# A change to a kernel

A Trainium2 kernel in Tile for eight cores. Each change is traced through the code before it is run; then its result is given, and at the end why.

## The inputs

From the reference program:

~~~python
D_MODEL = 1024
BATCH = 1
SEQ = 128
DEPTH = 1
DEC_BATCH = 1
DEC_SEQ = 256
PAST_LEN = 128
GRID_W = 64
N_HEADS = 16
QK_NOPE_DIM = 64
QK_ROPE_DIM = 32
V_DIM = 64
Q_LORA = 384
KV_LORA = 256
ROPE_BASE = 10000.0
Q_BLOCK = 128
ATTN_SCALE = 1.0 / math.sqrt(QK_NOPE_DIM + QK_ROPE_DIM)
CONV_C = D_MODEL
CONV_K = 31
CONV_PAD = CONV_K // 2
N_EXPERTS = 64
TOP_K = 8
N_GROUPS = 8
TOPK_GROUPS = 4
EXPERT_FF = 256
ROUTED_SCALE = 2.5
EPS = 1e-6
N_MOD = 6
IN_COLS = Q_LORA + KV_LORA + QK_ROPE_DIM + 2 * CONV_C + 2 * D_MODEL
SPLITS = [Q_LORA, Q_LORA + KV_LORA, Q_LORA + KV_LORA + QK_ROPE_DIM,
          Q_LORA + KV_LORA + QK_ROPE_DIM + 2 * CONV_C]
kernel_name = "hybrid_mla_conformer_moe_dit_step"
_drawn_inputs = setup_float32
def setup_float32(seed: int = 0) -> dict:
    key = jax.random.key(0)
    ks = iter(jax.random.split(key, 40))
    def nrm(shape, scale=1.0):
        return jax.random.normal(next(ks), shape, jnp.float32) * scale
    def gain(shape):
        return 1.0 + 0.05 * jax.random.normal(next(ks), shape, jnp.float32)
    L, D = DEPTH, D_MODEL
    return {
        'x_prompt': nrm((BATCH, SEQ, D)),
        'x_sample': nrm((DEC_BATCH, DEC_SEQ, D)),
        'cache_ckv': nrm((DEC_BATCH, L, PAST_LEN, KV_LORA)),
        'cache_krope': nrm((DEC_BATCH, L, PAST_LEN, QK_ROPE_DIM)),
        'c': nrm((DEC_BATCH, D)),
        'c_ctx': nrm((D,)),
        'mod_w': nrm((L, D, N_MOD * D), 0.5 * D ** -0.5),
        'mod_b': nrm((L, N_MOD * D), 0.02),
        'norm1_g': gain((L, D)),
        'w_in': nrm((L, D, IN_COLS), D ** -0.5),
        'q_norm_g': gain((L, Q_LORA)),
        'w_uq': nrm((L, Q_LORA, N_HEADS * (QK_NOPE_DIM + QK_ROPE_DIM)), Q_LORA ** -0.5),
        'kv_norm_g': gain((L, KV_LORA)),
        'w_ukv': nrm((L, KV_LORA, N_HEADS * (QK_NOPE_DIM + V_DIM)), KV_LORA ** -0.5),
        'w_o_attn': nrm((L, N_HEADS * V_DIM, D), (N_HEADS * V_DIM) ** -0.5),
        'conv_w': nrm((L, CONV_K, CONV_C), CONV_K ** -0.5),
        'conv_b': nrm((L, CONV_C), 0.02),
        'conv_ln_g': gain((L, CONV_C)),
        'conv_ln_b': nrm((L, CONV_C), 0.02),
        'w_pw2': nrm((L, CONV_C, D), CONV_C ** -0.5),
        'w_out': nrm((L, D, D), D ** -0.5),
        'norm2_g': gain((L, D)),
        'router_w': nrm((L, D, N_EXPERTS), D ** -0.5),
        'router_bias': nrm((L, N_EXPERTS), 0.01),
        'exp_w_gate': nrm((L, N_EXPERTS, D, EXPERT_FF), D ** -0.5),
        'exp_w_up': nrm((L, N_EXPERTS, D, EXPERT_FF), D ** -0.5),
        'exp_w_down': nrm((L, N_EXPERTS, EXPERT_FF, D), EXPERT_FF ** -0.5),
        'sh_w_gate': nrm((L, D, EXPERT_FF), D ** -0.5),
        'sh_w_up': nrm((L, D, EXPERT_FF), D ** -0.5),
        'sh_w_down': nrm((L, EXPERT_FF, D), EXPERT_FF ** -0.5),
        'final_g': gain((D,)),
    }
def setup_float32(seed=0):
    import zlib
    import numpy as np
    out = dict(_drawn_inputs(seed))
    spreads = {}
    factors = {'cache_ckv': 3.012,
     'cache_krope': 4.772,
     'q_norm_g': 8.0,
     'conv_b': 4.098,
     'conv_ln_g': 2.872,
     'conv_ln_b': 4.268}
    for name, (base, spread) in spreads.items():
        noise = np.random.default_rng([zlib.crc32(name.encode()), seed]).standard_normal(out[name].shape)
        drawn = base * np.exp(spread * noise) if base else spread * noise
        out[name] = __import__('jax').numpy.asarray(drawn.astype(out[name].dtype))
    for name, factor in factors.items():
        out[name] = (out[name] * factor).astype(out[name].dtype)
    return out
def setup_inputs():
    return {k: jnp.asarray(v).astype(jnp.bfloat16) for k, v in setup_float32(0).items()}
~~~

## The kernel

This version passes the check below. Parts that the changes do not touch are left out, as marked.

~~~python
import numpy as np
import concourse.bass as bass
from concourse import mybir
ACT = mybir.ActivationFunctionType
ALU = mybir.AluOpType
AX = mybir.AxisListType
BF = mybir.dt.bfloat16
F32 = mybir.dt.float32
H16 = mybir.dt.float16
A8 = ("core_a", "core_b", "hbm")
D = 1024
EPS = 1e-6
ATTN_SCALE = 1.0 / float(np.sqrt(96.0))
GROUPS = [list(range(8))]
CAP = 128
NPASS = 3
def input_shard_spec():
    return {
        "x_prompt": (None, A8, None),
        "x_sample": (None, A8, None),
        "c": (None, A8),
        "c_ctx": (A8,),
        "mod_w": (None, A8, None),
        "w_uq": (None, None, A8),
        "w_ukv": (None, None, A8),
        "conv_w": (None, None, A8),
        "conv_b": (None, A8),
        "exp_w_gate": (None, A8, None, None),
        "exp_w_up": (None, A8, None, None),
        "exp_w_down": (None, A8, None, None),
    }
def _rope_tables():
    pos = np.arange(256)
    inv = 10000.0 ** (-np.arange(8, dtype=np.float32) / 8.0)
    ang = np.stack([(pos // 64)[:, None] * inv, (pos % 64)[:, None] * inv], axis=1)
    cs = np.repeat(np.cos(ang)[:, :, None, :], 2, axis=2).reshape(256, 32).T
    sn = np.repeat(np.sin(ang)[:, :, None, :], 2, axis=2).reshape(256, 32).T
    return np.ascontiguousarray(np.stack([cs, sn], axis=1).astype(np.float32))
def _cst():
    i = np.arange(128)
    tri = (i[:, None] <= i[None, :]).astype(np.float16)
    one = np.ones((128, 128), np.float16)
    iota = np.broadcast_to(np.where(i < CAP, i + 1, 9999).astype(np.float16), (128, 128))
    return np.ascontiguousarray(np.concatenate([tri, one, iota], axis=1))
def kernel(tc, ins, outs):
    nc = tc.nc
    V, S, P, PE = nc.vector, nc.scalar, nc.gpsimd, nc.tensor
# ... lines 48 to 52 left out
    ADD_DEP = mybir.DependencyInfo(mybir.DependencyClass.Sync, mybir.DependencyReason.DATA)
    ET = mybir.EngineType
    with tc.sbuf_pool(name="sb", bufs=1) as sb:
        trunk_psum = tc.psum_pool(name="psum", bufs=8)
        pp = trunk_psum.__enter__()
        def T(name, shape, dt=H16, **k):
            return sb.tile(shape, dt, name=name, **k)
        cnt = [0]
        def PS(shape, dt=F32):
            cnt[0] += 1
            return pp.tile(shape, dt, name=f"ps{cnt[0]}", tag="ps")
        gate = [None]
        def load(out, in_):
            i = nc.sync.dma_start(out=out, in_=in_)
            if gate[0] is not None:
                tc.add_manual_dep(i.ins, gate[0].ins.name, ADD_DEP, reason="dma window")
            return i
        def kp(x):
            return x.rearrange("(k p) f -> p k f", p=128)
        every_mod1 = T("every_mod1", [128, 8, 48], F32)
        every_mod2 = T("every_mod2", [128, 8, 96])
        every_h = T("every_h", [128, 8, 8 * 48])
        every_lat = T("every_lat", [128, 8, 6 * 48])
# ... lines 76 to 78 left out
        every_h2 = T("every_h2", [128, 3, 1024])
        every_rt = T("every_rt", [128, 3, 8])
        every_y = [T(f"every_y{i}", [128, 8, 4 * 48]) for i in range(2)]
        shared = [every_mod1, every_mod2, every_h, every_lat, every_z, every_g, every_a, every_h2, every_rt] + every_y
        with tc.manual_schedule(engines={ET.SP, ET.Pool, ET.DVE, ET.Activation, ET.PE}), tc.collective(replica_groups=GROUPS, shared_outs=[t[:] for t in shared], sems=len(shared) + 1) as cc:
            semof = {id(t): s for t, s in zip(shared + ["out"], cc.sems)}
            out_sem = cc.sems[len(shared)]
            def gather(dst, src, pat="R p f -> S p R f"):
                inc = cc.remote_dma_broadcast_einops(dst[:], src, remote_sem=semof[id(dst)], repeat=pat)
                cc.wait_inc(semof[id(dst)], inc, acquire=[dst[:]])
            def a2a(dst, src, pat="R p S f -> S p R f"):
                inc = cc.remote_dma_broadcast_einops(dst[:], src, remote_sem=semof[id(dst)], rearrange=pat)
                cc.wait_inc(semof[id(dst)], inc, acquire=[dst[:]])
            c3 = T("c3", [128, 2], BF)
            load(c3[:, 0:1], ins["c_ctx"][:].rearrange("(d a) -> d a", a=1))
# ... lines 94 to 120 left out
            NR = r0 + 31
# ... lines 122 to 133 left out
            def load_wc(i):
                load(wc[:, :, i, :], kp(w_in[:, bass.ds(pid * 128 + (672, 1696, 2720, 3744)[i], 128)]))
# ... lines 136 to 143 left out
            def b3(m):
                return m.unsqueeze(3).broadcast_to([128, m.shape[1], 3, 16])
            def v3(t):
                return t.rearrange("p k (t j) -> p k t j", t=3)
# ... lines 148 to 179 left out
            qo = [0]
            def Q(shape, dt=H16):
                n = int(np.prod(shape))
                v = qslab[:, qo[0]:qo[0] + n]
                qo[0] += n
                v = v if dt == BF else v.bitcast(dt)
                return v.rearrange("p (a b) -> p a b", a=shape[0]) if len(shape) == 2 else v.rearrange("p (a b c) -> p a b c", a=shape[0], b=shape[1])
# ... lines 187 to 211 left out
            def vc(nm):
                a, b = col[nm]
                return vec[:, a:b]
# ... lines 215 to 274 left out
            def ld_cols(t, name, c, n):
                load(t[:, :, c:c + n], kp(ins[name][0][:, c:c + n]))
# ... lines 277 to 284 left out
            def conv_in(i):
                p = PS([128, 8, 48])
                for k in range(8):
                    PE.matmul(p[:], lhsT=wc[:, k, i, :], rhs=Hk[:, k], start=(k == 0), stop=(k == 7))
                if i == 1:
                    S.activation(out=tg[:], in_=p[:], func=ACT.Tanh, scale=0.5)
                elif i == 0:
                    V.scalar_tensor_tensor(out=zp[:, 15:143].rearrange("p (r j) -> p r j", r=8), in0=tg[:, :, 0:16], scalar=1.0, in1=p[:, :, 0:16], op0=ALU.add, op1=ALU.mult)
                    V.scalar_tensor_tensor(out=zp[:, 158:414].rearrange("p (r j) -> p r j", r=8), in0=tg[:, :, 16:48], scalar=1.0, in1=p[:, :, 16:48], op0=ALU.add, op1=ALU.mult)
                else:
                    S.activation(out=gth[:, i - 2], in_=p[:], func=ACT.Tanh, scale=0.5)
                    gate[0] = V.tensor_scalar(out=gt[:, :, i - 2, :], in0=gth[:, i - 2], scalar1=0.5, scalar2=0.5, op0=ALU.mult, op1=ALU.add)
# ... lines 297 to 345 left out
            def ld_gu(t, e):
                load(t[:, 0], kp(ins["exp_w_gate"][0, e]))
                load(t[:, 1], kp(ins["exp_w_up"][0, e]))
                wg.append(t[:, 0])
                wu.append(t[:, 1])
            def seq(t):
                return (t[:, 0:128].rearrange("p (r j) -> p r j", r=8), t[:, 128:384].rearrange("p (r j) -> p r j", r=8))
# ... lines 353 to 415 left out
            def scores(h):
                for qt in range(3):
                    nk, ko = (1, 0) if qt == 0 else (3, 128)
                    psx[h, qt] = PS([128, 384])
                    PE.matmul(psx[h, qt][:, 0:nk * 128], lhsT=qT[h][0:96, qt * 128:(qt + 1) * 128], rhs=kT[h][0:96, ko:ko + nk * 128], start=True, stop=True)
            def maxes(h):
                for qt in range(3):
                    nk = 1 if qt == 0 else 3
                    V.reduce_max(out=mx[:, h, qt:qt + 1], in_=psx[h, qt][:, 0:nk * 128], axis=AX.X, negate=True)
            def max_rows(h):
                pmr = PS([128, 384], H16)
                for qt in range(3):
                    PE.transpose(pmr[96:97, qt * 128:(qt + 1) * 128], mx[:, h, qt:qt + 1], idh[:])
                V.tensor_copy(qT[h][96:97, :], pmr[96:97, :])
            pTs = [aslab[:, 3072 + 768 * h:3840 + 768 * h].rearrange("p (a b) -> p a b", a=3) for h in range(2)]
            def probs(h):
                pss = PS([128, 2, 256])
                for i in range(2):
                    PE.matmul(pss[:, i, :], lhsT=kT[h][:, 128 + i * 128:256 + i * 128], rhs=qT[h][:, 128:384], start=True, stop=True)
                S.activation(out=pTs[h][:, 0:2, :], in_=pss[:], func=ACT.Exp)
                ps2 = PS([128, 384])
                PE.matmul(ps2[:, 0:256], lhsT=kT[h][:, 384:512], rhs=qT[h][:, 128:384], start=True, stop=True)
                PE.matmul(ps2[:, 256:384], lhsT=kT[h][:, 0:128], rhs=qT[h][:, 0:128], start=True, stop=True)
                pl = aslab[:, 4608 + 384 * h:4992 + 384 * h]
                S.activation(out=pl, in_=ps2[:], func=ACT.Exp)
                return pl
# ... lines 442 to 444 left out
            def values(h, pl):
                po = PS([128, 3, 66])
                for t in range(2):
                    for i in range(3):
                        pr = pTs[h][:, i, t * 128:t * 128 + 128] if i < 2 else pl[:, t * 128:t * 128 + 128]
                        PE.matmul(po[:, 1 + t, 0:65], lhsT=pr, rhs=vv[h][:, 1 + i, 0:65], start=(i == 0), stop=(i == 2))
                PE.matmul(po[:, 0, 0:65], lhsT=pl[:, 256:384], rhs=vv[h][:, 0, 0:65], start=True, stop=True)
                V.reciprocal(rs[:, h], po[:, :, 64:65])
                V.tensor_tensor(out=atq[:, :, 64 * h:64 * h + 64], in0=po[:, :, 0:64], in1=rs[:, h].broadcast_to([128, 3, 64]), op=ALU.mult)
# ... lines 454 to 502 left out
            load(cst[:], cst_d[:, :])
            tri, one1, iota1 = cst[:, 0:128], cst[:, 128:256], cst[:, 256:384]
            shw = T("shw", [128, 6144], BF, tag="sh12")
            shg = shw[:, 0:2048].rearrange("p (k f) -> p k f", k=8)
            shu = shw[:, 2048:4096].rearrange("p (k f) -> p k f", k=8)
# ... lines 508 to 512 left out
            load(wgu0[:, 0], kp(ins["exp_w_gate"][0, 0]))
            zt = T("zt", [128, 8, 48], F32, tag="tf", bufs=5)
            S.activation(out=zt[:], in_=zn[:], func=ACT.Tanh)
            pre = T("pre", [128, 4], F32)
            S.activation(out=pre[:, 0:1], in_=zt[:, 0, 0:1], func=ACT.Sqrt, scale=0.0, bias=eps[:])
            za = T("za", [128, 8, 48], tag="tb", bufs=5)
            V.scalar_tensor_tensor(out=za[:], in0=zt[:], scalar=1.0, in1=zn[:], op0=ALU.add, op1=ALU.mult)
            HS = [slice(0, 4), slice(4, 8)]
            def project(w, x, h):
                p = PS([128, 4, 48])
                for b in range(4):
                    for k in range(8):
                        PE.matmul(p[:, b, :], lhsT=w[:, k, (4 * h + b) * 128:(4 * h + b + 1) * 128], rhs=x[:, k, :], start=(k == 0), stop=(k == 7))
                return p
            pco = [project(wp, za, h) for h in range(2)]
            ckg = T("ckg", [128, 2, 128])
            a = col["kv_norm_g"][0]
            for k in range(2):
                P.tensor_scalar(out=ckg[:, k, :], in0=cks[:, k, 0:128], scalar1=vec[:, a + k:a + k + 1], scalar2=None, op0=ALU.mult)
            krp = T("krp", [96, 128])
            P.tensor_copy(krp[:].rearrange("p (r j) -> p r j", r=8), Lk[0:96, 5, :, 0:16])
            mod2 = T("mod2", [128, 32, 3], F32)
            V.tensor_reduce(out=mod2[:].rearrange("p a b -> p (a b)"), in_=every_mod2[:].rearrange("p r f -> p f r"), axis=AX.X, op=ALU.add)
            A2 = T("A2", [128, 8, 3], F32)
            V.tensor_tensor(out=A2[:], in0=mod2[:, 16:24, :], in1=vc("norm2_g").unsqueeze(2).broadcast_to([128, 8, 3]), op=ALU.mult)
            g1m, s2m, g2m = mod2[:, 0:8, :], mod2[:, 8:16, :], mod2[:, 24:32, :]
            def gates(i, h):
                return every_g[:, 4 * h:4 * h + 4, :].rearrange("p (b i) (s j) -> p i b s j", i=2, s=2)[:, i]
            def pairs(x):
                return x.rearrange("p (b s) j -> p b s j", s=2)
            mixc = T("mixc", [128, 8, 48], F32, tag="rp")
            for h in range(2):
                V.tensor_tensor(out=pairs(mixc[:, HS[h]]), in0=pairs(pco[h][:]), in1=gates(1, h), op=ALU.mult)
            s2x = T("s2x", [128, 8, 48], tag="tb", bufs=5)
            P.tensor_copy(v3(s2x[:]), b3(s2m))
            s2o = T("s2o", [48, 1024], tag="t2", bufs=3)
            rsh = T("rsh", [48, 64], F32)
            def shift_terms():
                ps2 = PS([48, 8, 128], H16)
                for k in range(8):
                    PE.transpose(ps2[:, k, :], s2x[:, k, :], idh[:])
                S.copy(s2o[:], ps2[:].rearrange("p a b -> p (a b)"))
                prs = PS([48, 64])
                for k in range(8):
                    PE.matmul(prs[:], lhsT=s2x[:, k, :], rhs=rw[:, k, :], start=(k == 0), stop=(k == 7))
                S.copy(rsh[:], prs[:])
# ... lines 559 to 595 left out
            inc = cc.remote_dma_broadcast_einops(every_h2[:], h2o[:], remote_sem=semof[id(every_h2)], repeat="R (t j) d -> S (R j) t d", sizes={"j": 16})
            cc.wait_inc(semof[id(every_h2)], inc, acquire=[every_h2[:]])
            V.tensor_scalar(out=scr[:], in0=scr[:], scalar1=0.5, scalar2=0.5, op0=ALU.mult, op1=ALU.add)
            slc = T("slc", [48, 8, 8], F32)
# ... lines 600 to 620 left out
            inc = cc.remote_dma_broadcast_einops(every_rt[:], gat[:], remote_sem=semof[id(every_rt)], rearrange="R (t j) (S e) -> S (R j) t e", sizes={"j": 16, "e": 8})
            cc.wait_inc(semof[id(every_rt)], inc, acquire=[every_rt[:]])
            ph2t = PS([128, 8, 48], H16)
            for k in range(8):
# ... lines 625 to 664 left out
            wd1 = T("wd1", [128, 4, 2, 1024], BF, tag="wp")
            wd = [wd0[:, e] for e in range(4)] + [wd1[:, e] for e in range(4)]
            def ld_d(e):
                load(wd[e], kp(ins["exp_w_down"][0, e]))
            ld_d(0)
            nc.sync.dma_start(out=outs[2][0, 0], in_=cko[:, 0:256])
# ... lines 671 to 676 left out
            for e in (4, 6):
                t = T(f"wgu{e}", [128, 2, 2, 8, 256], BF, tag="wo" if e == 4 else "wt")
                for i in range(2):
                    ld_gu(t[:, i], e + i)
                    ld_d(e + i)
            psq = tc.psum_pool(name="psum_moe", bufs=1)
            mp = psq.__enter__()
            gub = [mp.tile([128, 4, 128], F32, name=f"gub{i}") for i in range(2)]
            xb = [mp.tile([128, 4, 128], F32, name=f"xb{i}") for i in range(2)]
            for t in gub + xb:
                S.activation(out=t[:], in_=ones[:].unsqueeze(1).broadcast_to([128, 4, 128]), func=ACT.Copy, scale=0.0)
            def MP(shape, dt=F32):
                cnt[0] += 1
                return mp.tile(shape, dt, name=f"mp{cnt[0]}", tag="mp", bufs=4)
            psl = T("psl", [128, 6144], BF, tag="h12")
            oh = psl[:, 0:3072].rearrange("p (t e s) -> p t e s", t=3, e=8)
            ohT = psl[:, 3072:6144].rearrange("p (e c) -> p e c", e=8)
            yT = T("yT", [128, 2, 8, 4, 48], tag="q6")
            M = T("M", [128, 3, 8])
            V.tensor_scalar(out=M[:], in0=every_rt[:], scalar1=0.0, scalar2=None, op0=ALU.is_gt)
            pcn = MP([128, 8])
            for t in range(3):
                PE.matmul(pcn[:], lhsT=one1, rhs=M[:, t, :], start=(t == 0), stop=(t == 2))
            ppos = MP([128, 3, 8])
            for t in range(3):
                for u in range(t):
                    PE.matmul(ppos[:, t, :], lhsT=one1, rhs=M[:, u, :], start=(u == 0), stop=False)
                PE.matmul(ppos[:, t, :], lhsT=tri, rhs=M[:, t, :], start=(t == 0), stop=True)
            I32 = mybir.dt.int32
            rank = T("rank", [128, 3, 8], F32)
            V.tensor_tensor(out=rank[:], in0=ppos[:], in1=M[:], op=ALU.mult)
            num = T("num", [1, 10], I32)
            V.tensor_scalar(out=num[:, 0:8], in0=pcn[0:1, :], scalar1=float(CAP), scalar2=1.0, op0=ALU.min, op1=ALU.max)
            gsl = T("gsl", [128, 8], F32)
            shp = [PE.shape_register(e) for e in range(8)]
            shx = PE.shape_register(8)
            yX = [T(f"yX{i}", [128, 2, 384], BF, tag="tf", bufs=5) for i in range(4)]
            for t in yX:
                P.memset(t[:], 0.0)
            yh = every_h[:].rearrange("p r f -> p (r f)")
            ye = [None] * 6 + [yh[:, 0:1024], yh[:, 1024:2048]]
            def one_hot(dst, rk):
                for t in range(3):
                    V.tensor_scalar(out=dst[:, t, :], in0=iota1, scalar1=rk[:, t:t + 1], scalar2=None, op0=ALU.is_equal)
            def experts(tag):
                xe = [None] * 8
                hid = [None] * 8
                def gather_x(e):
                    xe[e] = sb.tile([128, 8, 128], BF, name=f"xe{tag}{e}", tag="xe", bufs=2)
                    for h in range(2):
                        for b in range(4):
                            for t in range(3):
                                PE.matmul(xb[h][:, b, :].shape_from_register(shp[e]), lhsT=every_h2[:, t, (4 * h + b) * 128:(4 * h + b + 1) * 128], rhs=oh[:, t, e, :].shape_from_register(shp[e]), start=(t == 0), stop=(t == 2))
                        (V.tensor_copy if h else S.copy)(xe[e][:, 4 * h:4 * h + 4, :], xb[h][:])
                def gate_up(e):
                    pgs = MP([128, 1])
                    for t in range(3):
                        PE.matmul(pgs[:], lhsT=oh[:, t, e, :], rhs=every_rt[:, t, e:e + 1], start=(t == 0), stop=(t == 2))
                    V.tensor_copy(gsl[:, e:e + 1], pgs[:])
                    pgu = gub[e % 2]
                    for i in range(4):
                        w = (wg if i < 2 else wu)[e]
                        f = i % 2
                        for k in range(8):
                            PE.matmul(pgu[:, i, :].shape_from_register(shp[e]), lhsT=w[:, k, f * 128:(f + 1) * 128], rhs=xe[e][:, k, :].shape_from_register(shp[e]), start=(k == 0), stop=(k == 7))
                    sg = sb.tile([128, 2, 128], H16, name=f"sg{tag}{e}", tag="sg", bufs=2)
                    S.activation(out=sg[:], in_=pgu[:, 0:2, :], func=ACT.Silu)
                    hid[e] = sb.tile([128, 2, 128], H16, name=f"hid{tag}{e}", tag="hid", bufs=2)
                    V.tensor_tensor(out=hid[e][:], in0=sg[:], in1=pgu[:, 2:4, :], op=ALU.mult)
                    pot = MP([128, 3, 128], BF)
                    for t in range(3):
                        PE.transpose(pot[:, t, :], oh[:, t, e, :], ident[:])
                    S.copy(ohT[:, e, :], pot[:].rearrange("p t c -> p (t c)"))
                def down(e):
                    for h in range(2):
                        py = MP([128, 512])
                        for f in range(2):
                            PE.matmul(py[:], lhsT=hid[e][:, f, :], rhs=wd[e][:, f, 512 * h:512 * h + 512], start=(f == 0), stop=(f == 1))
                        if h:
                            V.tensor_scalar(out=ye[e][:, 512:1024], in0=py[:], scalar1=gsl[:, e:e + 1], scalar2=None, op0=ALU.mult)
                        else:
                            S.activation(out=ye[e][:, 0:512], in_=py[:], func=ACT.Copy, scale=gsl[:, e:e + 1])
                gather_x(0)
                for e in range(8):
                    if e < 7:
                        gather_x(e + 1)
                    if e == 0:
                        ysl = T("ysl", [128, 6, 1024], tag="sh12")
                        ye[0:6] = [ysl[:, i, :] for i in range(6)]
                    if 0 < e < 6:
                        one_hot(oh[:, :, e + 2, :], rank[:, :, e + 2])
                    gate_up(e)
                    if e > 0:
                        down(e - 1)
                down(7)
            def combine(pc, b, extra):
                for e in range(8):
                    PE.matmul(pc, lhsT=ye[e][:, b * 128:(b + 1) * 128], rhs=ohT[:, e, :], start=(e == 0), stop=(e == 7))
                    if extra and e == 0:
                        PE.matmul(pc.shape_from_register(shx), lhsT=ident[:], rhs=yX[b // 2][:, b % 2, :].shape_from_register(shx), start=False, stop=False)
            cmax = T("cmax", [1, 1], F32)
            V.reduce_max(out=cmax[:], in_=pcn[0:1, :], axis=AX.X)
            V.tensor_scalar(out=num[:, 9:10], in0=cmax[:], scalar1=float(CAP), scalar2=None, op0=ALU.is_gt)
            V.tensor_scalar(out=num[:, 8:9], in0=num[:, 9:10], scalar1=383.0, scalar2=1.0, op0=ALU.mult, op1=ALU.add)
            one_hot(oh[:, :, 0, :], rank[:, :, 0])
            _, cnts = nc.values_load_multi_w_load_instructions(num[0:1, 0:9], engines=[ET.PE], min_val=1, max_val=384, skip_runtime_bounds_check_because="the counts are clamped to [1, CAP] and the extent is 1 or 384")
            more = nc.values_load(num[0:1, 9:10], min_val=0, max_val=1)
            for q in range(2):
                PE.move_shape(shp[4 * q:4 * q + 4], [[(1, cnts[4 * q + i])] for i in range(4)])
            PE.move_shape([shx], [[(1, cnts[8])]])
            rkx = T("rkx", [128, (NPASS - 1) * 8, 3], F32)
            gex = T("gex", [128, 3], H16)
            ohx = T("ohx", [128, 3, 128], BF, tag="tb", bufs=5)
            xex = sb.tile([128, 8, 128], BF, name="xex", tag="xe", bufs=2)
            sgx = sb.tile([128, 2, 128], H16, name="sgx", tag="sg", bufs=2)
            hidx = sb.tile([128, 2, 128], H16, name="hidx", tag="hid", bufs=2)
            wgx, wux, wdx = wg[7], wu[7], wd[7]
            def ld_x(dst, src):
                nc.sync.dma_start(out=dst, in_=src)
            with tc.If(more > 0, preferred_fallthrough_block=True, label="overflow"):
                for p in range(1, NPASS):
                    V.tensor_scalar(out=rkx[:, (p - 1) * 8:p * 8, :], in0=rank[:].rearrange("p t e -> p e t"), scalar1=-float(CAP * p), scalar2=None, op0=ALU.add)
                with tc.For_i(0, 8, 1) as ex:
                    ld_x(wgx, ins["exp_w_gate"][0, bass.ds(ex, 1)].rearrange("a (k p) f -> p (a k) f", p=128))
                    ld_x(wux, ins["exp_w_up"][0, bass.ds(ex, 1)].rearrange("a (k p) f -> p (a k) f", p=128))
                    ld_x(wdx, ins["exp_w_down"][0, bass.ds(ex, 1)].rearrange("a (k p) f -> p (a k) f", p=128))
                    V.tensor_copy(gex[:], every_rt[:, :, bass.ds(ex, 1)].rearrange("p t a -> p (t a)"))
                    with tc.For_i(0, NPASS - 1, 1) as px:
                        for t in range(3):
                            V.tensor_scalar(out=ohx[:, t, :], in0=iota1, scalar1=rkx[:, bass.ds(px * 8 + ex, 1), t], scalar2=None, op0=ALU.is_equal)
                        for b in range(8):
                            for t in range(3):
                                PE.matmul(xb[b // 4][:, b % 4, :], lhsT=every_h2[:, t, b * 128:(b + 1) * 128], rhs=ohx[:, t, :], start=(t == 0), stop=(t == 2))
                        S.copy(xex[:, 0:4, :], xb[0][:])
                        V.tensor_copy(xex[:, 4:8, :], xb[1][:])
                        for t in range(3):
                            PE.matmul(gub[1][:, 3, 0:1], lhsT=ohx[:, t, :], rhs=gex[:, t:t + 1], start=(t == 0), stop=(t == 2))
                        V.tensor_copy(gsl[:, 7:8], gub[1][:, 3, 0:1])
                        for i in range(4):
                            for k in range(8):
                                PE.matmul(gub[0][:, i, :], lhsT=(wgx if i < 2 else wux)[:, k, (i % 2) * 128:(i % 2) * 128 + 128], rhs=xex[:, k, :], start=(k == 0), stop=(k == 7))
                        S.activation(out=sgx[:], in_=gub[0][:, 0:2, :], func=ACT.Silu)
                        V.tensor_tensor(out=hidx[:], in0=sgx[:], in1=gub[0][:, 2:4, :], op=ALU.mult)
                        potx = gub[1][:].rearrange("p a b -> p (a b)")[:, 0:192].bitcast(BF).rearrange("p (a b) -> p a b", a=3)
                        for t in range(3):
                            PE.transpose(potx[:, t, :], ohx[:, t, :], ident[:])
                        S.copy(ohT[:, 7, :], potx.rearrange("p a b -> p (a b)"))
                        for h in range(2):
                            for f in range(2):
                                PE.matmul(xb[h][:].rearrange("p a b -> p (a b)"), lhsT=hidx[:, f, :], rhs=wdx[:, f, 512 * h:512 * h + 512], start=(f == 0), stop=(f == 1))
                            V.tensor_scalar(out=ye[7][:, 512 * h:512 * h + 512], in0=xb[h][:].rearrange("p a b -> p (a b)"), scalar1=gsl[:, 7:8], scalar2=None, op0=ALU.mult)
                        for b in range(8):
                            pcx = gub[b % 2][:].rearrange("p a b -> p (a b)")[:, 0:384]
                            PE.matmul(pcx, lhsT=ye[7][:, b * 128:(b + 1) * 128], rhs=ohT[:, 7, :], start=True, stop=True)
                            yx = yX[b // 2][:, b % 2, :]
                            V.tensor_tensor(out=yx, in0=yx, in1=pcx, op=ALU.add)
                ld_x(wgx, kp(ins["exp_w_gate"][0, 7]))
                ld_x(wux, kp(ins["exp_w_up"][0, 7]))
                ld_x(wdx, kp(ins["exp_w_down"][0, 7]))
            for e in (1, 2):
                one_hot(oh[:, :, e, :], rank[:, :, e])
            experts("m")
            S.activation(out=pre[:, 2:3], in_=gsl[:, 7:8], func=ACT.Sqrt, scale=0.0, bias=eps[:])
            for b in range(8):
                pc = MP([128, 3, 8, 16])
                combine(pc[:].rearrange("p t r j -> p (t r j)"), b, True)
                yv = yT[:, b // 4, :, b % 4, :].rearrange("p r (t j) -> p t r j", t=3)
                S.activation(out=yv[:, 0], in_=pc[:, 0], func=ACT.Copy, scale=g2m[:, b, 0:1])
                V.tensor_scalar(out=yv[:, 1:3], in0=pc[:, 1:3], scalar1=g2m[:, b, 1:2], scalar2=None, op0=ALU.mult)
                if b % 4 == 3:
                    a2a(every_y[b // 4], yT[:, b // 4].rearrange("p s b j -> p s (b j)"))
# ... lines 848 to 852 left out
            gdg = T("gdg", [128, 8, 128], tag="rp")
            P.affine_select(out=gdg[:], in_=fg16[:].unsqueeze(2).broadcast_to([128, 8, 128]), pattern=[[0, 8], [-1, 128]], compare_op=ALU.is_equal, fill=0.0, base=0, channel_multiplier=1)
            x3 = T("x3", [128, 8, 48], tag="tb", bufs=5)
            q3 = T("q3", [128, 8, 48], BF, tag="tb", bufs=5)
            pst3 = pp.tile([48, 1], F32, name="pst3")
            pyo = [pp.tile([48, 4, 128], F32, name=f"pyo{h}") for h in range(2)]
            for h in range(2):
                hs = slice(4 * h, 4 * h + 4)
                psy = pp.tile([128, 4, 48], F32, name=f"psy{h}")
                for r in range(8):
                    PE.matmul(psy[:].rearrange("p b j -> p (b j)"), lhsT=idh[:], rhs=every_y[h][:, r, :], start=(r == 0), stop=(r == 7))
                V.tensor_tensor(out=x3[:, hs, :], in0=psy[:], in1=x2s[:, hs, :], op=ALU.add)
                S.activation(out=q3[:, hs, :], in_=x3[:, hs, :], func=ACT.Square)
                for b in range(4):
                    PE.matmul(pyo[h][:, b, :], lhsT=x3[:, 4 * h + b, :], rhs=gdg[:, 4 * h + b, :], start=True, stop=True)
            for k in range(8):
                PE.matmul(pst3[:], lhsT=q3[:, k, :], rhs=ones[:, 0:1], start=(k == 0), stop=(k == 7))
# ... lines 870 to 884 left out
~~~

## The check

Each version is built for the chip and then run in the instruction-level simulator with its race detector on. The run must end, and the outputs must be finite and agree with the reference within bounds. A version can fail by a data race, a semaphore race, a deadlock, NaN or inf, wrong values, a read of memory that it has not written, or a refusal by the build. The simulator fills memory that was never written with NaN and refuses most reads of bytes that still belong to an earlier tile. Tile gives a tile its slot at its first write; tiles of one tag take their slots in the order in which the code first writes them, while other ready work may be reordered; a deadlock over slots is found when the kernel is built.

## Change 1, to the kernel above

~~~diff
--- before.py
+++ after.py
@@ -14,6 +14,8 @@
 GROUPS = [list(range(8))]
 CAP = 128
 NPASS = 3
+KB = 3
+REG = 128 * KB
 def input_shard_spec():
     return {
         "x_prompt": (None, A8, None),
@@ -525,6 +527,11 @@
                         PE.matmul(p[:, b, :], lhsT=w[:, k, (4 * h + b) * 128:(4 * h + b + 1) * 128], rhs=x[:, k, :], start=(k == 0), stop=(k == 7))
                 return p
             pco = [project(wp, za, h) for h in range(2)]
+            psl = T("psl", [128, 6144], tag="h12")
+            ohT = psl[:, 0:768 * KB].rearrange("p (k c) -> p k c", k=2 * KB)
+            goh = [psl[:, 2304 + 1536 * q:3840 + 1536 * q].rearrange("p (t s) -> p t s", t=3) for q in range(2)]
+            for q in range(2):
+                P.memset(goh[q], 0.0)
             ckg = T("ckg", [128, 2, 128])
             a = col["kv_norm_g"][0]
             for k in range(2):
@@ -683,109 +690,69 @@
             mp = psq.__enter__()
             gub = [mp.tile([128, 4, 128], F32, name=f"gub{i}") for i in range(2)]
             xb = [mp.tile([128, 4, 128], F32, name=f"xb{i}") for i in range(2)]
-            for t in gub + xb:
+            yb = [mp.tile([128, 4, 128], F32, name=f"yb{i}") for i in range(2)]
+            for t in xb + gub + yb:
                 S.activation(out=t[:], in_=ones[:].unsqueeze(1).broadcast_to([128, 4, 128]), func=ACT.Copy, scale=0.0)
             def MP(shape, dt=F32):
                 cnt[0] += 1
-                return mp.tile(shape, dt, name=f"mp{cnt[0]}", tag="mp", bufs=4)
-            psl = T("psl", [128, 6144], BF, tag="h12")
-            oh = psl[:, 0:3072].rearrange("p (t e s) -> p t e s", t=3, e=8)
-            ohT = psl[:, 3072:6144].rearrange("p (e c) -> p e c", e=8)
+                return mp.tile(shape, dt, name=f"mp{cnt[0]}", tag="mp", bufs=2)
             yT = T("yT", [128, 2, 8, 4, 48], tag="q6")
             M = T("M", [128, 3, 8])
             V.tensor_scalar(out=M[:], in0=every_rt[:], scalar1=0.0, scalar2=None, op0=ALU.is_gt)
-            pcn = MP([128, 8])
+            rtf = T("rtf", [128, 3, 8], F32)
+            V.tensor_copy(rtf[:], every_rt[:])
+            pcn = MP([128, 24])
+            pcm = pcn[:, 8:18].rearrange("p (q i) -> p q i", q=2)
             for t in range(3):
-                PE.matmul(pcn[:], lhsT=one1, rhs=M[:, t, :], start=(t == 0), stop=(t == 2))
+                PE.matmul(pcn[:, 0:8], lhsT=one1, rhs=M[:, t, :], start=(t == 0), stop=(t == 2))
             ppos = MP([128, 3, 8])
             for t in range(3):
                 for u in range(t):
                     PE.matmul(ppos[:, t, :], lhsT=one1, rhs=M[:, u, :], start=(u == 0), stop=False)
                 PE.matmul(ppos[:, t, :], lhsT=tri, rhs=M[:, t, :], start=(t == 0), stop=True)
+            for q in range(2):
+                for i in range(1, 5):
+                    for t in range(3):
+                        for u in range(i):
+                            PE.matmul(pcm[:, q, i:i + 1], lhsT=one1, rhs=M[:, t, 4 * q + u:4 * q + u + 1], start=(t == 0 and u == 0), stop=(t == 2 and u == i - 1))
             I32 = mybir.dt.int32
             rank = T("rank", [128, 3, 8], F32)
             V.tensor_tensor(out=rank[:], in0=ppos[:], in1=M[:], op=ALU.mult)
-            num = T("num", [1, 10], I32)
-            V.tensor_scalar(out=num[:, 0:8], in0=pcn[0:1, :], scalar1=float(CAP), scalar2=1.0, op0=ALU.min, op1=ALU.max)
-            gsl = T("gsl", [128, 8], F32)
+            num = T("num", [1, 20], I32)
+            V.tensor_scalar(out=num[:, 0:8], in0=pcn[0:1, 0:8], scalar1=float(CAP), scalar2=1.0, op0=ALU.min, op1=ALU.max)
             shp = [PE.shape_register(e) for e in range(8)]
-            shx = PE.shape_register(8)
-            yX = [T(f"yX{i}", [128, 2, 384], BF, tag="tf", bufs=5) for i in range(4)]
+            shx = [PE.shape_register(8 + q) for q in range(2)]
+            yX = [T(f"yX{i}", [128, 2, 384], tag="tf", bufs=5) for i in range(4)]
             for t in yX:
                 P.memset(t[:], 0.0)
-            yh = every_h[:].rearrange("p r f -> p (r f)")
-            ye = [None] * 6 + [yh[:, 0:1024], yh[:, 1024:2048]]
-            def one_hot(dst, rk):
+            ysl = T("ysl", [128, 6, 1024], tag="sh12")
+            YT = [t[:].rearrange("p r f -> p (r f)")[:, 0:2048].rearrange("p (b s) -> p b s", b=4) for t in (every_h, every_lat)]
+            ohr = [None] * 8
+            def one_hot(e):
+                ohr[e] = T(f"ohr{e}", [128, 3, 128], BF, tag="tb", bufs=5)
                 for t in range(3):
-                    V.tensor_scalar(out=dst[:, t, :], in0=iota1, scalar1=rk[:, t:t + 1], scalar2=None, op0=ALU.is_equal)
-            def experts(tag):
-                xe = [None] * 8
-                hid = [None] * 8
-                def gather_x(e):
-                    xe[e] = sb.tile([128, 8, 128], BF, name=f"xe{tag}{e}", tag="xe", bufs=2)
-                    for h in range(2):
-                        for b in range(4):
-                            for t in range(3):
-                                PE.matmul(xb[h][:, b, :].shape_from_register(shp[e]), lhsT=every_h2[:, t, (4 * h + b) * 128:(4 * h + b + 1) * 128], rhs=oh[:, t, e, :].shape_from_register(shp[e]), start=(t == 0), stop=(t == 2))
-                        (V.tensor_copy if h else S.copy)(xe[e][:, 4 * h:4 * h + 4, :], xb[h][:])
-                def gate_up(e):
-                    pgs = MP([128, 1])
-                    for t in range(3):
-                        PE.matmul(pgs[:], lhsT=oh[:, t, e, :], rhs=every_rt[:, t, e:e + 1], start=(t == 0), stop=(t == 2))
-                    V.tensor_copy(gsl[:, e:e + 1], pgs[:])
-                    pgu = gub[e % 2]
-                    for i in range(4):
-                        w = (wg if i < 2 else wu)[e]
-                        f = i % 2
-                        for k in range(8):
-                            PE.matmul(pgu[:, i, :].shape_from_register(shp[e]), lhsT=w[:, k, f * 128:(f + 1) * 128], rhs=xe[e][:, k, :].shape_from_register(shp[e]), start=(k == 0), stop=(k == 7))
-                    sg = sb.tile([128, 2, 128], H16, name=f"sg{tag}{e}", tag="sg", bufs=2)
-                    S.activation(out=sg[:], in_=pgu[:, 0:2, :], func=ACT.Silu)
-                    hid[e] = sb.tile([128, 2, 128], H16, name=f"hid{tag}{e}", tag="hid", bufs=2)
-                    V.tensor_tensor(out=hid[e][:], in0=sg[:], in1=pgu[:, 2:4, :], op=ALU.mult)
-                    pot = MP([128, 3, 128], BF)
-                    for t in range(3):
-                        PE.transpose(pot[:, t, :], oh[:, t, e, :], ident[:])
-                    S.copy(ohT[:, e, :], pot[:].rearrange("p t c -> p (t c)"))
-                def down(e):
-                    for h in range(2):
-                        py = MP([128, 512])
-                        for f in range(2):
-                            PE.matmul(py[:], lhsT=hid[e][:, f, :], rhs=wd[e][:, f, 512 * h:512 * h + 512], start=(f == 0), stop=(f == 1))
-                        if h:
-                            V.tensor_scalar(out=ye[e][:, 512:1024], in0=py[:], scalar1=gsl[:, e:e + 1], scalar2=None, op0=ALU.mult)
-                        else:
-                            S.activation(out=ye[e][:, 0:512], in_=py[:], func=ACT.Copy, scale=gsl[:, e:e + 1])
-                gather_x(0)
-                for e in range(8):
-                    if e < 7:
-                        gather_x(e + 1)
-                    if e == 0:
-                        ysl = T("ysl", [128, 6, 1024], tag="sh12")
-                        ye[0:6] = [ysl[:, i, :] for i in range(6)]
-                    if 0 < e < 6:
-                        one_hot(oh[:, :, e + 2, :], rank[:, :, e + 2])
-                    gate_up(e)
-                    if e > 0:
-                        down(e - 1)
-                down(7)
-            def combine(pc, b, extra):
-                for e in range(8):
-                    PE.matmul(pc, lhsT=ye[e][:, b * 128:(b + 1) * 128], rhs=ohT[:, e, :], start=(e == 0), stop=(e == 7))
-                    if extra and e == 0:
-                        PE.matmul(pc.shape_from_register(shx), lhsT=ident[:], rhs=yX[b // 2][:, b % 2, :].shape_from_register(shx), start=False, stop=False)
-            cmax = T("cmax", [1, 1], F32)
-            V.reduce_max(out=cmax[:], in_=pcn[0:1, :], axis=AX.X)
-            V.tensor_scalar(out=num[:, 9:10], in0=cmax[:], scalar1=float(CAP), scalar2=None, op0=ALU.is_gt)
-            V.tensor_scalar(out=num[:, 8:9], in0=num[:, 9:10], scalar1=383.0, scalar2=1.0, op0=ALU.mult, op1=ALU.add)
-            one_hot(oh[:, :, 0, :], rank[:, :, 0])
-            _, cnts = nc.values_load_multi_w_load_instructions(num[0:1, 0:9], engines=[ET.PE], min_val=1, max_val=384, skip_runtime_bounds_check_because="the counts are clamped to [1, CAP] and the extent is 1 or 384")
-            more = nc.values_load(num[0:1, 9:10], min_val=0, max_val=1)
+                    V.tensor_scalar(out=ohr[e][:, t, :], in0=iota1, scalar1=rank[:, t, e:e + 1], scalar2=None, op0=ALU.is_equal)
+            V.tensor_scalar(out=num[:, 8:18].rearrange("p (q i) -> p q i", q=2)[:, :, 1:5], in0=pcm[0:1, :, 1:5], scalar1=float(REG), scalar2=None, op0=ALU.min)
+            ext = T("ext", [1, 2], F32)
+            V.tensor_scalar(out=ext[:], in0=pcm[0:1, :, 4], scalar1=256.0, scalar2=383.0, op0=ALU.is_gt, op1=ALU.mult)
+            cmax = T("cmax", [1, 2], F32)
+            V.reduce_max(out=cmax[:, 0:1], in_=pcn[0:1, 0:8], axis=AX.X)
+            V.reduce_max(out=cmax[:, 1:2], in_=pcm[0:1, :, 4], axis=AX.X)
+            V.tensor_scalar(out=num[:, 8:9], in0=ext[:, 0:1], scalar1=1.0, scalar2=None, op0=ALU.add)
+            V.tensor_scalar(out=num[:, 13:14], in0=ext[:, 1:2], scalar1=1.0, scalar2=None, op0=ALU.add)
+            V.tensor_scalar(out=cmax[:, 1:2], in0=cmax[:, 1:2], scalar1=float(CAP - REG), scalar2=cmax[:, 0:1], op0=ALU.add, op1=ALU.max)
+            V.tensor_scalar(out=num[:, 18:19], in0=cmax[:, 1:2], scalar1=float(CAP), scalar2=None, op0=ALU.is_gt)
+            one_hot(0)
+            _, cnts = nc.values_load_multi_w_load_instructions(num[0:1, 0:8], engines=[ET.PE], min_val=1, max_val=128, skip_runtime_bounds_check_because="the counts are clamped to [1, CAP]")
+            _, exts = nc.values_load_multi_w_load_instructions(num[0:1, 8:14], engines=[ET.PE], min_val=0, max_val=384, skip_runtime_bounds_check_because="the extents are 1 or 384 and the offsets are clamped to REG")
+            more = nc.values_load(num[0:1, 18:19], min_val=0, max_val=1)
             for q in range(2):
                 PE.move_shape(shp[4 * q:4 * q + 4], [[(1, cnts[4 * q + i])] for i in range(4)])
-            PE.move_shape([shx], [[(1, cnts[8])]])
-            rkx = T("rkx", [128, (NPASS - 1) * 8, 3], F32)
+            PE.move_shape(shx, [[(1, exts[0])], [(1, exts[5])]])
+            offf = T("offf", [128, 8], F32)
+            rkx = T("rkx", [128, NPASS * 8, 3], F32)
             gex = T("gex", [128, 3], H16)
+            gsx = T("gsx", [128, 1], F32)
             ohx = T("ohx", [128, 3, 128], BF, tag="tb", bufs=5)
             xex = sb.tile([128, 8, 128], BF, name="xex", tag="xe", bufs=2)
             sgx = sb.tile([128, 2, 128], H16, name="sgx", tag="sg", bufs=2)
@@ -794,14 +761,22 @@
             def ld_x(dst, src):
                 nc.sync.dma_start(out=dst, in_=src)
             with tc.If(more > 0, preferred_fallthrough_block=True, label="overflow"):
-                for p in range(1, NPASS):
-                    V.tensor_scalar(out=rkx[:, (p - 1) * 8:p * 8, :], in0=rank[:].rearrange("p t e -> p e t"), scalar1=-float(CAP * p), scalar2=None, op0=ALU.add)
+                oq = offf[:].rearrange("p (q i) -> p q i", q=2)
+                V.memset(oq[:, :, 0:1], 0.0)
+                V.tensor_copy(oq[:, :, 1:4], pcm[:, :, 1:4])
+                V.tensor_scalar(out=offf[:], in0=offf[:], scalar1=float(REG), scalar2=-1.0, op0=ALU.min, op1=ALU.mult)
+                V.tensor_scalar(out=offf[:], in0=offf[:], scalar1=float(REG), scalar2=float(CAP), op0=ALU.add, op1=ALU.min)
+                for p in range(NPASS):
+                    for t in range(3):
+                        V.tensor_tensor(out=rkx[:, p * 8:p * 8 + 8, t], in0=rank[:, t, :], in1=offf[:], op=ALU.subtract)
+                    if p:
+                        V.tensor_scalar(out=rkx[:, p * 8:p * 8 + 8, :], in0=rkx[:, p * 8:p * 8 + 8, :], scalar1=-float(CAP * p), scalar2=None, op0=ALU.add)
                 with tc.For_i(0, 8, 1) as ex:
                     ld_x(wgx, ins["exp_w_gate"][0, bass.ds(ex, 1)].rearrange("a (k p) f -> p (a k) f", p=128))
                     ld_x(wux, ins["exp_w_up"][0, bass.ds(ex, 1)].rearrange("a (k p) f -> p (a k) f", p=128))
                     ld_x(wdx, ins["exp_w_down"][0, bass.ds(ex, 1)].rearrange("a (k p) f -> p (a k) f", p=128))
                     V.tensor_copy(gex[:], every_rt[:, :, bass.ds(ex, 1)].rearrange("p t a -> p (t a)"))
-                    with tc.For_i(0, NPASS - 1, 1) as px:
+                    with tc.For_i(0, NPASS, 1) as px:
                         for t in range(3):
                             V.tensor_scalar(out=ohx[:, t, :], in0=iota1, scalar1=rkx[:, bass.ds(px * 8 + ex, 1), t], scalar2=None, op0=ALU.is_equal)
                         for b in range(8):
@@ -811,7 +786,7 @@
                         V.tensor_copy(xex[:, 4:8, :], xb[1][:])
                         for t in range(3):
                             PE.matmul(gub[1][:, 3, 0:1], lhsT=ohx[:, t, :], rhs=gex[:, t:t + 1], start=(t == 0), stop=(t == 2))
-                        V.tensor_copy(gsl[:, 7:8], gub[1][:, 3, 0:1])
+                        V.tensor_copy(gsx[:], gub[1][:, 3, 0:1])
                         for i in range(4):
                             for k in range(8):
                                 PE.matmul(gub[0][:, i, :], lhsT=(wgx if i < 2 else wux)[:, k, (i % 2) * 128:(i % 2) * 128 + 128], rhs=xex[:, k, :], start=(k == 0), stop=(k == 7))
@@ -820,26 +795,103 @@
                         potx = gub[1][:].rearrange("p a b -> p (a b)")[:, 0:192].bitcast(BF).rearrange("p (a b) -> p a b", a=3)
                         for t in range(3):
                             PE.transpose(potx[:, t, :], ohx[:, t, :], ident[:])
-                        S.copy(ohT[:, 7, :], potx.rearrange("p a b -> p (a b)"))
+                        S.copy(ohT[:, 0, :], potx.rearrange("p a b -> p (a b)"))
                         for h in range(2):
                             for f in range(2):
                                 PE.matmul(xb[h][:].rearrange("p a b -> p (a b)"), lhsT=hidx[:, f, :], rhs=wdx[:, f, 512 * h:512 * h + 512], start=(f == 0), stop=(f == 1))
-                            V.tensor_scalar(out=ye[7][:, 512 * h:512 * h + 512], in0=xb[h][:].rearrange("p a b -> p (a b)"), scalar1=gsl[:, 7:8], scalar2=None, op0=ALU.mult)
+                            V.tensor_scalar(out=ysl[:, 0, 512 * h:512 * h + 512], in0=xb[h][:].rearrange("p a b -> p (a b)"), scalar1=gsx[:], scalar2=None, op0=ALU.mult)
                         for b in range(8):
                             pcx = gub[b % 2][:].rearrange("p a b -> p (a b)")[:, 0:384]
-                            PE.matmul(pcx, lhsT=ye[7][:, b * 128:(b + 1) * 128], rhs=ohT[:, 7, :], start=True, stop=True)
+                            PE.matmul(pcx, lhsT=ysl[:, 0, b * 128:(b + 1) * 128], rhs=ohT[:, 0, :], start=True, stop=True)
                             yx = yX[b // 2][:, b % 2, :]
                             V.tensor_tensor(out=yx, in0=yx, in1=pcx, op=ALU.add)
                 ld_x(wgx, kp(ins["exp_w_gate"][0, 7]))
                 ld_x(wux, kp(ins["exp_w_up"][0, 7]))
                 ld_x(wdx, kp(ins["exp_w_down"][0, 7]))
-            for e in (1, 2):
-                one_hot(oh[:, :, e, :], rank[:, :, e])
-            experts("m")
-            S.activation(out=pre[:, 2:3], in_=gsl[:, 7:8], func=ACT.Sqrt, scale=0.0, bias=eps[:])
+            one_hot(1)
+            one_hot(2)
+            _, offs = nc.values_load_multi_w_load_instructions(num[0:1, 9:17], engines=[ET.DVE, ET.Activation], min_val=0, max_val=384, skip_runtime_bounds_check_because="the offsets are clamped to REG")
+            def window(e):
+                i = e % 4
+                return slice(0, 128) if i == 0 else bass.ds(offs[(e // 4) * 5 + i - 1], 128)
+            xe = [None] * 8
+            hid = [None] * 8
+            def gather_x(e):
+                xe[e] = sb.tile([128, 8, 128], BF, name=f"xe{e}", tag="xe", bufs=2)
+                for h in range(2):
+                    for b in range(4):
+                        for t in range(3):
+                            PE.matmul(xb[h][:, b, :].shape_from_register(shp[e]), lhsT=every_h2[:, t, (4 * h + b) * 128:(4 * h + b + 1) * 128], rhs=ohr[e][:, t, :].shape_from_register(shp[e]), start=(t == 0), stop=(t == 2))
+                    (V.tensor_copy if h else S.copy)(xe[e][:, 4 * h:4 * h + 4, :], xb[h][:])
+            def gate_up(e):
+                pgu = gub[e % 2]
+                for i in range(4):
+                    w = (wg if i < 2 else wu)[e]
+                    f = i % 2
+                    for k in range(8):
+                        PE.matmul(pgu[:, i, :].shape_from_register(shp[e]), lhsT=w[:, k, f * 128:(f + 1) * 128], rhs=xe[e][:, k, :].shape_from_register(shp[e]), start=(k == 0), stop=(k == 7))
+                sg = sb.tile([128, 2, 128], H16, name=f"sg{e}", tag="sg", bufs=2)
+                S.activation(out=sg[:], in_=pgu[:, 0:2, :], func=ACT.Silu)
+                hid[e] = sb.tile([128, 2, 128], H16, name=f"hid{e}", tag="hid", bufs=2)
+                V.tensor_tensor(out=hid[e][:], in0=sg[:], in1=pgu[:, 2:4, :], op=ALU.mult)
+                for t in range(3):
+                    V.tensor_scalar(out=goh[e // 4][:, t, window(e)], in0=iota1, scalar1=rank[:, t, e:e + 1], scalar2=rtf[:, t, e:e + 1], op0=ALU.is_equal, op1=ALU.mult)
+            def down(e):
+                for h in range(2):
+                    for b in range(4):
+                        for f in range(2):
+                            PE.matmul(yb[h][:, b, :].shape_from_register(shp[e]), lhsT=wd[e][:, f, (4 * h + b) * 128:(4 * h + b + 1) * 128], rhs=hid[e][:, f, :].shape_from_register(shp[e]), start=(f == 0), stop=(f == 1))
+                    (V.tensor_copy if h else S.copy)(YT[h][:, :, window(e)], yb[h][:])
+            def slots_t(q):
+                for k in range(KB):
+                    pot = MP([128, 3, 128], H16)
+                    for t in range(3):
+                        PE.transpose(pot[:, t, :], goh[q][:, t, k * 128:(k + 1) * 128], idh[:])
+                    S.copy(ohT[:, KB * q + k, :], pot[:].rearrange("p t c -> p (t c)"))
+            def rows_t(q):
+                for k in range(KB):
+                    pyt = MP([128, 8, 128], H16)
+                    for b in range(8):
+                        PE.transpose(pyt[:, b, :], YT[b // 4][:, b % 4, k * 128:(k + 1) * 128], idh[:])
+                    yk = ysl[:, KB * q + k, :].rearrange("p (b d) -> p b d", b=8)
+                    S.copy(yk[:, 0:4], pyt[:, 0:4])
+                    V.tensor_copy(yk[:, 4:8], pyt[:, 4:8])
+            def combine(pc, q, b, first):
+                bs = slice(b * 128, (b + 1) * 128)
+                PE.matmul(pc, lhsT=ysl[:, KB * q, bs], rhs=ohT[:, KB * q, :], start=first, stop=False)
+                if KB > 2:
+                    PE.matmul(pc.shape_from_register(shx[q]), lhsT=ysl[:, KB * q + 2, bs], rhs=ohT[:, KB * q + 2, :].shape_from_register(shx[q]), start=False, stop=False)
+                PE.matmul(pc, lhsT=ysl[:, KB * q + 1, bs], rhs=ohT[:, KB * q + 1, :], start=False, stop=True)
+            def combine_a(b):
+                pc = MP([128, 384])
+                combine(pc[:], 0, b, True)
+                yx = yX[b // 2][:, b % 2, :]
+                V.tensor_tensor(out=yx, in0=yx, in1=pc[:], op=ALU.add)
+            gather_x(0)
+            for e in range(8):
+                if e < 7:
+                    gather_x(e + 1)
+                if 0 < e < 6:
+                    one_hot(e + 2)
+                if e > 0:
+                    down(e - 1)
+                if e == 5:
+                    rows_t(0)
+                if e >= 6:
+                    for b in range(4):
+                        combine_a(4 * (e - 6) + b)
+                gate_up(e)
+                if e == 4:
+                    slots_t(0)
+            slots_t(1)
+            down(7)
+            rows_t(1)
+            S.activation(out=pre[:, 2:3], in_=rtf[:, 0, 0:1], func=ACT.Sqrt, scale=0.0, bias=eps[:])
             for b in range(8):
                 pc = MP([128, 3, 8, 16])
-                combine(pc[:].rearrange("p t r j -> p (t r j)"), b, True)
+                pcf = pc[:].rearrange("p t r j -> p (t r j)")
+                PE.matmul(pcf, lhsT=idh[:], rhs=yX[b // 2][:, b % 2, :], start=True, stop=False)
+                combine(pcf, 1, b, False)
                 yv = yT[:, b // 4, :, b % 4, :].rearrange("p r (t j) -> p t r j", t=3)
                 S.activation(out=yv[:, 0], in_=pc[:, 0], func=ACT.Copy, scale=g2m[:, b, 0:1])
                 V.tensor_scalar(out=yv[:, 1:3], in0=pc[:, 1:3], scalar1=g2m[:, b, 1:2], scalar2=None, op0=ALU.mult)
~~~

### Trace

1. Hunks in order.
   - Constants: `KB = 3`, `REG = 384`.
   - `psl` (tag `h12`) moves up after `pco`, becomes H16, and is split into `ohT` (columns 0:2304, six blocks of 384) and `goh[0]`, `goh[1]` (2304:3840 and 3840:5376, each 3 × 512). GpSimd zeroes both `goh`.
   - PSUM: two `yb` tiles are added and `mp` goes from 4 slots to 2.
   - Counting: `pcn` widens to 24 columns with `pcm` as a view of 8:18; `num` widens to 20.
   - `shx` becomes two registers, `yX` becomes H16, and `YT` views `every_h` and `every_lat`.
   - `one_hot(e)` now makes a tile `ohr{e}` (tag `tb`).
   - Overflow branch: `offf`, three passes, `gsx`, `ysl[:, 0]`, `ohT[:, 0]`.
   - Expert loop: `window`, `down` into `YT`, `slots_t`, `rows_t`, `combine`, `combine_a`.
   - Final combine: `yX` enters by an identity matmul, then group 1.

2. PSUM space. `gub`, `xb` and `yb` are [128,4,128] F32 = 2048 B, so 6 banks; `mp` has 2 slots. That is 8 banks of 8. The largest `MP` tile is `pyt` [128,8,128] H16 = 2048 B, one bank. It fits.

3. Do the `pcm` groups damage `pcn[:, 0:8]` in the same bank? `start=(t == 0 and u == 0)` opens each one-column group and `stop` closes it before the next begins. The Trainium skill's PSUM page says `first_mm` clears bits over the bank but not data, and a finished group receives no later accumulating matmul. Totals stand. Columns 8 and 13 of `pcn` are never written; the reads take `1:5`, `4` and `1:4` only, so nothing unwritten is read.

4. `num` indices. The rearranged 8:18 with `[:, :, 1:5]` writes columns 9 to 12 and 14 to 17; 8, 13 and 18 are written separately. `num[0:1, 8:14]` gives `exts[0]` = column 8 and `exts[5]` = column 13, the two extents. `num[0:1, 9:17]` gives `offs[0..2]` = columns 9 to 11 and `offs[5..7]` = 14 to 16, matching `offs[(e // 4) * 5 + i - 1]`. Column 19 is unread. The indices agree.

5. Bounds of `window(e)`. The greatest offset is 384, and 384 + 128 = 512, the width of both `goh[q]` (1536/3) and a `YT` block (2048/4). `every_lat` has 8 × 288 = 2304 columns and 2048 are used. No access leaves its tile.

6. Overflow condition. `cmax[:, 1:2]` becomes max(total − 256, largest count), compared with 128: true if a group total exceeds 384 or a count exceeds 128. `offf` becomes min(128, 384 − min(off, 384)), the slots served in the main path, and the three passes start from there. Nothing is skipped.

7. New operands. `scalar2=rtf[:, t, e:e + 1]` and `scalar1=rank[...]` are both F32 [P,1]; the Trainium skill's VectorE page asks for one dtype for two pointer scalars, which is met. Transposes of `goh` and `YT` are H16 into H16 PSUM with `idh`, with even unit-step runs of 128. `P.memset(goh[q], 0.0)` touches SBUF only. These are legal.

8. Is `psl` early a danger? It waits for the earlier `h12` tile's last reader. That tile's lines are left out, so whether any of its reads follow the memset is not decided here.

9. Rotating tiles. `ohr{e}` has 768 B, the size of the largest other `tb` tiles. In trip e, `gather_x(e + 1)` reads `ohr[e+1]` and `one_hot(e + 2)` follows: trip 1 reads `ohr2` (written before the loop) and writes `ohr3`; trip 5 reads `ohr6` and writes `ohr7`; trip 6 reads `ohr7`. Writers precede readers. `hid` has two slots: `down(e - 1)` precedes `gate_up(e)` in the trip, so no cycle appears. `mp` tiles `pcn` and `ppos` are last read in the branch, before the first `pot`.

10. Unwritten parts of `YT`. With four experts of about 48 tokens the last window ends near 144 + 128 = 272, so columns 272 to 383 keep old gathered values. `goh` is zero there, so their product is zero for finite data. `every_h` and `every_lat` are gather destinations; the gather sources are left out, so finiteness of every row cannot be read directly.

11. Order of `goh`. `gate_up(3)` finishes `goh[0]`. `slots_t(0)` follows `gate_up(4)`, which writes `goh[4 // 4]` = `goh[1]`. The two groups have separate buffers. `ohT` blocks 0 to 2 are right.

12. `YT`, by contrast, has no group index: `(V.tensor_copy if h else S.copy)(YT[h][:, :, window(e)], yb[h][:])`. When is it emptied relative to group 1's first write?
    - Trip 1: `down(0)` writes columns 0:128.
    - Trip 2: `down(1)` writes from offset c0, about 48.
    - Trip 3: `down(2)`, from about 96.
    - Trip 4: `down(3)`, from about 144. Group 0 is now complete.
    - Trip 5: `if e > 0: down(e - 1)` runs `down(4)`. Here 4 % 4 = 0, so `window(4)` is `slice(0, 128)`, and columns 0:128 of both halves of `YT` are overwritten. Only after it comes `if e == 5: rows_t(0)`.

13. Could the scheduler still give `rows_t(0)` the old bytes? Both accesses are to the same tile; program order makes the copy of `down(4)` a write followed by the read of `PE.transpose(... YT[b // 4][:, b % 4, k * 128 ...])`. Tile's dependency tracking then makes the transpose wait for that write, so it reads the new contents. It is an ordered read, not a race.

14. Effect. `rows_t(0)` with k = 0 fills `ysl[:, 0, :]` from columns 0:128. These should be expert 0's tokens, expert 1's, and the first part of expert 2's. They now hold expert 4's rows in slots below its count, and above it whatever `yb` kept from earlier experts or from its zeroing. `combine_a` multiplies them by `ohT[:, 0, :]`, which still maps slots to the tokens and gates of experts 0 to 2. Those tokens receive another expert's output. For about 192 slots in group 0, about 128 are wrong on each core, two thirds of the group and a third of all routed output.

15. Group 1 afterwards. `rows_t(1)` follows `down(7)`, and expert 4's columns survive where later windows do not cover them, so group 1 is right. `combine(pcf, 1, b, False)` adds to the identity matmul of `yX`, whose `start=True` opens the group. The final sum carries group 0's error unchanged through `g2m` into `every_y`.

16. Weighing. Steps 2 to 7, 9 and 11 close; steps 8 and 10 depend on left-out lines and show no fault. Step 12 is certain on every schedule: `down(4)` clobbers `YT[:, :, 0:128]` before `rows_t(0)` reads it. The values are finite, and with ROUTED_SCALE 2.5 a third of the routed contribution misassigned should far exceed a tolerance. The forecast is a run that ends with wrong values.

Verdict before the run: it gives wrong values (chance of passing: 4 in 100).

### Result

The version was refused by the build.

~~~text
AssertionError: this matmul with shape_from_register operands is refused. Verified on hardware, with 128 partitions in rhs and in out at tile_position (0, 0): bf16 without a perf_mode; fp8 DoubleRow / DoubleRowSwInterleave without is_transpose. Got perf_mode=None, rhs dtype float16, 128 partitions in rhs and 128 in out at (0, 0), is_transpose=false on TRN2
~~~

## Trying a fix

The message allows a bf16 rhs without perf_mode for a register-shaped matmul and got float16. In code order, `down(0)` in trip 1 meets this first: change 1 made `hid[e]`, still H16, the rhs with `shape_from_register(shp[e])`; formerly it was the lhsT of a plain matmul. The same slip stands in `combine`: its `shx[q]` matmul takes `ohT`, now a view of the H16 `psl`. The rhs of `gather_x` and `gate_up` are already BF. A repair that keeps the register extents, without a `perf_mode`, must supply bf16 in both places. A BF `hid` tile and a BF view of the `ohT` bytes do so without extra space. Behind the refusal waits step 12's fault, certain from the printed order, so `rows_t(0)` is moved before `down(4)`.

~~~diff
--- before.py
+++ after.py
@@ -529,5 +529,5 @@
             pco = [project(wp, za, h) for h in range(2)]
             psl = T("psl", [128, 6144], tag="h12")
-            ohT = psl[:, 0:768 * KB].rearrange("p (k c) -> p k c", k=2 * KB)
+            ohT = psl[:, 0:768 * KB].bitcast(BF).rearrange("p (k c) -> p k c", k=2 * KB)
             goh = [psl[:, 2304 + 1536 * q:3840 + 1536 * q].rearrange("p (t s) -> p t s", t=3) for q in range(2)]
             for q in range(2):
@@ -833,5 +833,5 @@
                 sg = sb.tile([128, 2, 128], H16, name=f"sg{e}", tag="sg", bufs=2)
                 S.activation(out=sg[:], in_=pgu[:, 0:2, :], func=ACT.Silu)
-                hid[e] = sb.tile([128, 2, 128], H16, name=f"hid{e}", tag="hid", bufs=2)
+                hid[e] = sb.tile([128, 2, 128], BF, name=f"hid{e}", tag="hid", bufs=2)
                 V.tensor_tensor(out=hid[e][:], in0=sg[:], in1=pgu[:, 2:4, :], op=ALU.mult)
                 for t in range(3):
@@ -874,8 +874,8 @@
                 if 0 < e < 6:
                     one_hot(e + 2)
+                if e == 5:
+                    rows_t(0)
                 if e > 0:
                     down(e - 1)
-                if e == 5:
-                    rows_t(0)
                 if e >= 6:
                     for b in range(4):
~~~

All four register-shaped matmul sites now take a bf16 rhs, and byte totals stay the same. `rows_t(0)` reads `YT` after `down(3)` and before `down(4)`. The new cost is rounding: hidden values and the gates in `ohT` drop to bf16, which the bounds should bear. Open risks are the dynamic windows on two engines, the early `psl` slot, and the `tb` tiles, whose left-out neighbours cannot be seen. A pass is more likely than not. Chance of passing: 70 in 100.

The patched version passed the check.

The run confirms that the build accepts the patched version and that its outputs agree within bounds; it was not run on a chip. The patch cures the refusal for the check. It gives up fp16 precision in the hidden values and in the gates held in `ohT`. `rows_t(0)` could equally stand at the end of trip 4, after `down(3)`. The move of `rows_t(0)` was not tested alone.

## Why change 1 failed

The rule comes from the message: without a `perf_mode`, the builder accepts only a bf16 rhs in a matmul with `shape_from_register` operands. In the kernel before the change every such rhs, `oh`, `xe` and `yX`, was BF, and the H16 `hid` had no register shape.

The second rule is that, in a buffer which two groups share, the bytes still needed must be read before the next group's first write to them. Tile keeps the program order of that write and that read, so it cannot restore the old bytes. Before the change each expert had its own `ye[e]`.

On a chip. The build refuses this version, so no program exists and nothing reaches a chip.

The trace in hindsight. Step 7 failed. It checked scalar pointers, transposes and the memset, ended with "These are legal", and never took up the new register-shaped rhs operands in `down` and `combine`. A list of the register-shaped rhs operands before the change would have shown BF throughout, and `hid` moving from `lhsT` to such an rhs while still H16. Step 1 had noted that `psl` became H16, and no later step followed that into `combine`. Step 16 then counted step 7 among the steps that close.

Step 9 has a false detail without effect: `ppos` is last read by the multiply that makes `rank`, before the branch, and only `pcn`, through `pcm`, is read inside it.

Steps 12 to 14 found a separate fault, which the printed order supports. No run showed its effect, because the build stops first, so step 16's forecast of a run that ends with wrong values was false. In the patched version `rows_t(0)` stands before `down(e - 1)` in trip 5.

To carry over. When a change adds `shape_from_register` to a matmul, moves a tile from `lhsT` to such an rhs, or changes the dtype of such an rhs, trace that rhs back to its tile's dtype and through any `bitcast` to the view's dtype: without a `perf_mode` this builder accepts a bf16 rhs there and refuses float16.
